# Conditioned transformer layer with two attention branches and a convolutional MLP

A Trainium2 kernel in Tile, and a series of changes to it. Each change is traced through the code, then its result is given.

The kernel forms adaptive-norm factors, projects the normalised input for two attention families, and interleaves attention units with filler matmul work; fp32 operands are split into F32R high and low parts and multiplied in three matmuls. The attention output is projected, gated and added to `x`, and the result `x1` is normalised again for the MLP. The MLP's up projection runs 22 tiles (`NF`), each with seven block products combined by DVE sums in `c`, and a depthwise convolution helper `conv` works on channel tiles of length `S`. The down projection runs 22 iterations for each of two sequence halves, accumulating in eight PSUM banks. Tile derives all semaphores from tile accesses, and rings of slots per tag (`raw`, `w2`, `s`, `ws`, `c`, `u`) bound how far loads and splits run ahead.

## The inputs

The reference program's inputs, by name, type and shape:

~~~text
x: float32 [1, 1024, 1024]
c: float32 [1, 1024]
positions: int32 [1, 1024]
w_ada: float32 [1, 1024, 6144]
b_ada: float32 [1, 6144]
g_attn_norm: float32 [1, 1024]
w_in: float32 [1, 1024, 1952]
g_q_latent: float32 [1, 256]
g_kv_latent: float32 [1, 128]
w_q_up: float32 [1, 256, 768]
w_kv_up: float32 [1, 128, 1024]
g_mla_q: float32 [1, 96]
g_mla_k: float32 [1, 96]
g_ca_q: float32 [1, 64]
g_ca_k: float32 [1, 64]
rel_bias: float32 [1, 8, 257]
w_out: float32 [1, 1024, 1024]
g_mlp_norm: float32 [1, 1024]
w_up: float32 [1, 1024, 5632]
conv_w: float32 [1, 3, 5632]
conv_b: float32 [1, 5632]
w_down: float32 [1, 2816, 1024]
~~~

## The kernel

This version passes the check below. Parts that the changes do not touch are left out, as marked.

~~~python
import math
from contextlib import ExitStack
import numpy as np
import concourse.bacc as bacc
import concourse.bass as bass
import concourse.tile as tile
from concourse import mybir
from concourse.bass_utils import run_bass_kernel_spmd
from concourse.masks import make_identity
F32 = mybir.dt.float32
F32R = mybir.dt.float32r
F16 = mybir.dt.float16
BF16 = mybir.dt.bfloat16
I32 = mybir.dt.int32
AF = mybir.ActivationFunctionType
ALU = mybir.AluOpType
AX = mybir.AxisListType
PSUM = bass.MemoryType.PSUM
MUL, ADD, SUB, MIN, MAX = ALU.mult, ALU.add, ALU.subtract, ALU.min, ALU.max
P = 128
D = 1024
S = 1024
NT = S // P
ND = D // P
FF = 2816
NF = FF // P
EPS = 1e-6
BIG = 1e30
QR, KVR, ROPE, NOPE, VD = 256, 128, 32, 64, 64
QK = NOPE + ROPE
HD = 64
NM = QR + KVR + ROPE
GRP = 2
GSTEP, LAG = 2, 4
DEPTH = 3
OFF_S, OFF_P, OFF_V = 400, 200, 200
P_BUFS, HL_BUFS, PT_BUFS, TB = 3, 3, 3, 1
MODE_C = "1111"
MODE_M = "1111"
PSCALE, VSCALE = 2.0 ** 15, 2.0 ** 14
R_CA, R_MLA = 1.9, 0.5
C_C, C_GA, C_GM, C_B, C_GQL, C_GKL = 0, 8, 16, 24, 72, 74
C_CAQ, C_CAK, C_MQ, C_MK = 75, 76, 77, 78
C_INV, C_RQ, C_RK = 79, 95, 127
C_RB = 159
C_CV = 167
NC_PACK = C_CV + 44 * 4
TWO_PI = 2.0 * math.pi
MAGIC = 12582912.0
def _grid(x, q):
    return round(x / q) * q
def layer_kernel(ctx, tc, I, out):
    nc = tc.nc
    pe, act, dve, pool, sp = nc.tensor, nc.scalar, nc.vector, nc.gpsimd, nc.sync
    def f32(ap):
        return ap.bitcast(F32)
    def scale_pool(o, i, s):
        pool.tensor_scalar(o, i, s, 1.0, op0=MUL, op1=MUL)
    def hi_of(eng, o, i):
        if eng == "a":
            act.activation(o, i, AF.Copy)
        elif eng == "p":
            pool.tensor_scalar(o, i, 1.0, 0.0, op0=MUL, op1=ADD)
        else:
            dve.tensor_copy(o, i)
    def lo_of(eng, o, i, hi):
        (pool if eng == "p" else dve).tensor_tensor(o, i, f32(hi), op=SUB)
    cst = ctx.enter_context(tc.tile_pool(name="cst", bufs=1))
    dram = ctx.enter_context(tc.tile_pool(name="dram", bufs=1, space=bass.MemoryType.DRAM))
    oT_d = dram.tile([ND, P, S], F32, name="oT_d")
    part_d = dram.tile([NT, P, D], F32, name="part_d")
    ga_d = dram.tile([P, D], F32, name="ga_d")
    x1_d = dram.tile([NT, P, D], F32, name="x1_d")
    g_d = dram.tile([NF, P, S], F32, name="g_d")
    pk = cst.tile([P, NC_PACK], F32, name="pk")
    sp.dma_start(pk[:], I["pack"])
    pos_i = cst.tile([P, NT], I32, name="pos_i")
    ident = cst.tile([P, P], F32, name="ident")
    make_identity(nc, ident)
    ones = cst.tile([P, P], F32, name="ones")
    pool.memset(ones[:], 1.0)
    nhalf = cst.tile([P, 1], F32, name="nhalf")
    pool.memset(nhalf[:], -0.5)
    modT = cst.tile([P, 4, ND], F32, name="modT")
    cs = cst.tile([P, ND], F32, name="cs")
    act.activation(cs[:], pk[:, C_C:C_C + ND], AF.Silu)
    gk_ca = cst.tile([P, 1], F32, name="gk_ca")
    dve.scalar_tensor_tensor(gk_ca[:], pk[:, C_CAQ:C_CAQ + 1], -(HD ** -0.5),
                             pk[:, C_CAK:C_CAK + 1], op0=MUL, op1=MUL)
    gk_m = cst.tile([P, 1], F32, name="gk_m")
# ... lines 91 to 93 left out
    def rsqrt_mean(r, ss, n, cols=None):
        sc = ss if cols is None else ss[:, cols]
        pool.tensor_scalar(sc, sc, 1.0 / n, EPS, op0=MUL, op1=ADD)
        pool.tensor_tensor(r, ss, nhalf[:].to_broadcast(list(r.shape)), op=ALU.pow)
    right = tc.tile_pool(name="hw", bufs=1, side="right")
    hw = right.__enter__()
    att_pg = tc.tile_pool(name="apg", bufs=1, side="left")
    apg = att_pg.__enter__()
    tabq = apg.tile([P, NT, 64], F32, name="tabq")
    tabk = apg.tile([P, NT, 64], F32, name="tabk")
    kr = apg.tile([P, NT, ROPE], F32, name="kr")
    ssr = cst.tile([P, NT], F32, name="ssr")
    psA = tc.tile_pool(name="psA", bufs=1, space=PSUM)
    ps = psA.__enter__()
    startp = tc.tile_pool(name="start", bufs=1, side="left")
    st = startp.__enter__()
    def rtile(name, shape=(P, 512), dt=F32):
        return apg.tile(list(shape), dt, name=name, tag="R", bufs=4)
    def qtile(name):
        return apg.tile([P, 512], F32, name=name, tag="sq", bufs=2)
    def atile(name):
        return apg.tile([P, 256], F32, name=name, tag="A", bufs=3)
    def pgtile(shape, dt, name):
        return apg.tile(shape, dt, name=name, tag="pg", bufs=6)
    def gemm3(pt, pairs, start=True, stop=True):
        n = len(pairs)
        for i, (sh, sl, mh, ml) in enumerate(pairs):
            pe.matmul(pt, sh, mh, start=(start and i == 0), stop=False)
            pe.matmul(pt, sh, ml, start=False, stop=False)
            pe.matmul(pt, sl, mh, start=False, stop=(stop and i == n - 1))
    trail = []
    def gemm3_f(pt, pairs, step=GSTEP):
        n, w = len(pairs), pt.shape[-1]
        for i0 in range(0, n, step):
            part = pairs[i0:i0 + step]
            if len(trail) > LAG:
                with tc.issue_after(trail[-1 - LAG]):
                    gemm3(pt, part, i0 == 0, i0 + step >= n)
            else:
                gemm3(pt, part, i0 == 0, i0 + step >= n)
            yield 3 * len(part) * max(107, w / 2.4 + 2.5)
    def load_w(name, src, ncol, he="a", ssw=None):
        tiles = []
        for k in range(ND):
            if ncol <= 256:
                w = hw.tile([P, 2, 256], F32R, name=f"{name}s{k}", tag="ws", bufs=16)
                hi, lo = w[:, 0, :ncol], w[:, 1, :ncol]
            else:
                wh = hw.tile([P, 512], F32R, name=f"{name}h{k}", tag="ws", bufs=16)
                wl = hw.tile([P, 512], F32R, name=f"{name}l{k}", tag="ws", bufs=16)
                hi, lo = wh[:, :ncol], wl[:, :ncol]
            for c0 in range(0, ncol, 256):
                c = slice(c0, min(c0 + 256, ncol))
                raw = hw.tile([P, 256], F32, name=f"{name}r{k}_{c0}", tag="wr", bufs=3)
                rw = raw[:, :c.stop - c0]
                sp.dma_start(rw, src[:, k, c])
                if ssw is not None:
                    junk = qtile(f"{name}j{k}")
                    act.activation(junk[:, :c.stop - c0], rw, AF.Square, accum_out=ssw[:, k:k + 1])
                hi_of(he, hi[:, c], rw)
                lo_of("p", lo[:, c], rw, hi[:, c])
            tiles.append((hi, lo))
        return tiles
    xs = []
    ssx = cst.tile([P, NT], F32, name="ssx")
    rx = cst.tile([P, NT], F32, name="rx")
    for t in range(NT):
        xt = pgtile([P, D], F32, f"x{t}") if t < 4 else st.tile([P, D], F32, name=f"x{t}", tag="x", bufs=4)
# ... lines 162 to 164 left out
    def load_ada(d):
        w = st.tile([P, ND, 2, P], F32, name=f"adaw_{d}", tag="wa", bufs=2)
        sp.dma_start(w[:], I["w_ada_a"][d])
        wada.append(w)
    load_ada(0)
    for t in range(NT):
        xt = xs[t]
        junk = st.tile([P, D], mybir.dt.bfloat16, name=f"xj{t}", tag="hv", bufs=2)
# ... lines 173 to 175 left out
    def mod_transpose(src, k, h, row, pspool, psum_tag, pb, hpool, tag, tmp, nbuf, veng, leng):
        pt = pspool.tile([P, 512], F32, name=f"ht_ps{row}_{k}_{h}", tag=psum_tag, bufs=pb)
        for j in range(4):
            pe.transpose(pt[:, j * P:(j + 1) * P], src(j), ident[:])
        pg = hpool.tile([P, 2, 512], F32R, name=f"hT{row}_{k}_{h}", tag=tag, bufs=nbuf)
        a, b = modT[:, row, k:k + 1], modT[:, row + 1, k:k + 1]
        act.activation(pg[:, 0], pt[:], AF.Identity, scale=a, bias=b)
        v = tmp.tile([P, 512], F32, name=f"hv{row}_{k}_{h}", tag="hv", bufs=2)
        if veng == "a":
            act.activation(v[:], pt[:], AF.Identity, scale=a, bias=b)
        else:
            dve.tensor_scalar(v[:], pt[:], a, b, op0=MUL, op1=ADD)
        (dve if leng == "v" else pool).tensor_tensor(pg[:, 1], v[:], f32(pg[:, 0]), op=SUB)
        return pg
    hT = {}
    wqk = load_w("wq0_", I["w_qk"][0], 256)
    qk0 = [ps.tile([P, 1024], F32, name=f"qk0_{i}", tag="S", bufs=2) for i in range(2)]
    for d in range(ND):
# ... lines 194 to 196 left out
        acc = apg.tile([P, 2, P], F32, name=f"adacc_{d}", tag="A", bufs=3)
# ... lines 198 to 200 left out
        pt = ps.tile([P, 512], F32, name=f"p_ada{d}", tag="mm", bufs=2)
        for i in range(2):
            pe.matmul(pt[:, i:i + 1], acc[:, i, :], ones[:, 0:1], start=True, stop=True)
        tmp = cst.tile([P, 1], F32, name=f"adat{d}", tag="adat", bufs=2)
        dve.tensor_scalar(tmp[:], pt[:, 0:1], pk[:, C_B + 8 + d:C_B + 9 + d], 1.0, op0=ADD, op1=ADD)
        dve.tensor_tensor(modT[:, 0, d:d + 1], tmp[:], pk[:, C_GA + d:C_GA + d + 1], op=MUL)
        dve.tensor_tensor(modT[:, 1, d:d + 1], pt[:, 1:2], pk[:, C_B + d:C_B + d + 1], op=ADD)
        for h in range(2):
# ... lines 209 to 215 left out
    def rope_tables():
        sp.dma_start(pos_i[:], I["pos"])
        buf = [st.tile([P, 8, NT, 16], F32, name=f"rt{i}", tag="x", bufs=4) for i in range(8)]
        cnt = [0]
        def T():
            cnt[0] += 1
            return buf[(cnt[0] - 1) // 8][:, (cnt[0] - 1) % 8]
        def rnd(src, q):
            o = T()
            dve.tensor_scalar(o, src, q, MAGIC, op0=MUL, op1=ADD)
            dve.tensor_scalar(o, o, MAGIC, None, op0=SUB)
            return o
        def fma(n, c, b):
            o = T()
            dve.scalar_tensor_tensor(o, n, c, b, op0=MUL, op1=ADD)
            return o
        p1 = _grid(TWO_PI, 2.0 ** -9)
        p2 = _grid(TWO_PI - p1, 2.0 ** -21)
        p3 = TWO_PI - p1 - p2
        def reduce(src):
            n = rnd(src, 1.0 / TWO_PI)
            r = fma(n, -p1, src)
            r = fma(n, -p2, r)
            return fma(n, -p3, r)
        pf = cst.tile([P, NT], F32, name="pf")
        dve.tensor_copy(pf[:], pos_i[:])
        ang = T()
        dve.tensor_tensor(ang, pf[:].unsqueeze(2).to_broadcast([P, NT, 16]),
                          pk[:, C_INV:C_INV + 16].unsqueeze(1).to_broadcast([P, NT, 16]), op=MUL)
        nh = rnd(ang, 2.0 ** -20)
        rem = fma(nh, -(2.0 ** 20), ang)
        nm = rnd(rem, 2.0 ** -8)
        lo = fma(nm, -(2.0 ** 8), rem)
        tot = reduce(lo)
        for n, w in ((nh, 2.0 ** 20), (nm, 2.0 ** 8)):
            c = w - round(w / TWO_PI) * TWO_PI
            c1 = _grid(c, 2.0 ** -9)
# ... lines 253 to 259 left out
        pi_s = 3.1415925
        sn, cn, cl, c2, cl2 = T(), T(), T(), T(), T()
        dve.tensor_scalar(cl, tot, pi_s, -pi_s, op0=MIN, op1=MAX)
        act.activation(sn, cl, AF.Sin)
        dve.tensor_scalar(c2, tot, math.pi / 2, None, op0=ADD)
        dve.tensor_scalar(cl2, reduce(c2), pi_s, -pi_s, op0=MIN, op1=MAX)
        act.activation(cn, cl2, AF.Sin)
        for tab, c0 in ((tabq, C_RQ), (tabk, C_RK)):
            for half, trig in ((0, cn), (1, sn)):
                for j in range(2):
                    o = half * 32 + j * 16
                    dve.tensor_tensor(tab[:, :, o:o + 16], trig,
                                      pk[:, c0 + j * 16:c0 + j * 16 + 16].unsqueeze(1)
                                      .to_broadcast([P, NT, 16]), op=MUL)
    rope_tables()
    startp.__exit__(None, None, None)
    att = tc.tile_pool(name="att", bufs=1, side="left", reuse_waits="tile")
    at = att.__enter__()
    vscale = {}
    def pow2_scale(nm, ssw, b2, n, fac):
        t = cst.tile([P, 3, ND], F32, name=f"vs{nm}")
        dve.tensor_tensor(t[:, 0, :n], ssw, b2, op=MUL)
        pt = ps.tile([P, 512], F32, name=f"vsp{nm}", tag="mm", bufs=2)
        pe.matmul(pt[:, :n], ones[:], t[:, 0, :n], start=True, stop=True)
        dve.tensor_reduce(t[:, 1, 0:1], pt[:, :n], axis=AX.X, op=ADD)
        dve.tensor_scalar(t[:, 1, 0:1], t[:, 1, 0:1], fac, 1e-30, op0=MUL, op1=ADD)
        pool.tensor_tensor(t[:, 1, 1:2], t[:, 1, 0:1], nhalf[:], op=ALU.pow)
        ab = cst.tile([P, 2], F32, name=f"vab{nm}")
        dve.tensor_scalar(t[:, 2, 0:1].bitcast(I32), t[:, 1, 1:2].bitcast(I32), 0x7F800000, None, op0=ALU.bitwise_and)
        dve.reciprocal(t[:, 2, 1:2], t[:, 2, 0:1])
        dve.tensor_scalar(t[:, 2, 1:2], t[:, 2, 1:2], 1.0001, None, op0=MUL)
        dve.tensor_scalar(t[:, 2, 1:2].bitcast(I32), t[:, 2, 1:2].bitcast(I32), 0x7F800000, None, op0=ALU.bitwise_and)
        dve.tensor_scalar(ab[:, 0:1], t[:, 2, 0:1], VSCALE, None, op0=MUL)
        dve.tensor_scalar(ab[:, 1:2], t[:, 2, 1:2], 1.0 / (VSCALE * PSCALE), None, op0=MUL)
        return ab[:, 0:1], ab[:, 1:2]
    hb = cst.tile([P, ND], F32, name="hb")
    dve.tensor_tensor(hb[:], modT[:, 1, :], modT[:, 1, :], op=MUL)
    hb2 = cst.tile([P, ND], F32, name="hb2")
    dve.tensor_tensor(hb2[:], modT[:, 0, :], modT[:, 0, :], op=MUL)
    dve.scalar_tensor_tensor(hb[:], hb[:], 1.0 / D, hb2[:], op0=MUL, op1=ADD)
    gb2 = cst.tile([P, 1], F32, name="gb2")
    dve.tensor_tensor(gb2[:], pk[:, C_GKL:C_GKL + 1], pk[:, C_GKL:C_GKL + 1], op=MUL)
    def qk_norm(src_psum, nm, qn, j0):
        raw = rtile(f"raw{nm}")
        act.activation(raw[:], src_psum, AF.Copy)
        sq = qtile(f"sq{nm}")
        act.activation(sq[:], raw[:], AF.Square)
        ss = cst.tile([P, 8], F32, name=f"ss{nm}", tag="ss", bufs=4)
        r = cst.tile([P, 8], F32, name=f"r{nm}", tag="rr", bufs=4)
        dve.tensor_reduce(ss[:], sq[:].rearrange("p (a b) -> p a b", a=8), axis=AX.X, op=ADD)
        rsqrt_mean(r[:], ss[:], HD)
        pool.tensor_tensor(qn[:, j0:j0 + 2, :].rearrange("p t (a b) -> p (t a) b", a=4),
                           raw[:].rearrange("p (a b) -> p a b", a=8),
                           r[:].unsqueeze(2).to_broadcast([P, 8, HD]), op=MUL)
    def proj2(pt, t0, w, ncol):
        for i in range(2):
            h, j = divmod(t0 + i, 4)
            sl = slice(j * P, (j + 1) * P)
            yield from gemm3_f(pt[:, i * ncol:(i + 1) * ncol],
                               [(hT[k, h][:, 0, sl], hT[k, h][:, 1, sl]) + w[k] for k in range(ND)])
    qns, vts = {}, {}
    def f_qk(p):
        w = load_w(f"wq{p}_", I["w_qk"][p], 256)
        for h in range(2):
            qns[p, h] = pgtile([P, 4, 256], F32, f"qn{p}_{h}")
        for t in range(0, NT, 2):
            pt = ps.tile([P, 512], F32, name=f"ipq{p}_{t}", tag="mm", bufs=2)
            yield from proj2(pt, t, w, 256)
            qk_norm(pt[:], f"{p}_{t}", qns[p, t // 4], t % 4)
    def f_v(pp):
        ssw = cst.tile([P, ND], F32, name=f"ssw{pp}")
# ... lines 331 to 333 left out
        for t in range(0, NT, 2):
            h, j = divmod(t, 4)
            if j == 0:
                for i in range(2):
                    vts[2 * pp + i, h] = apg.tile([P, 4, 2, 2, 64], F16, name=f"v{2 * pp + i}_{h}", tag="v16", bufs=6)
            pt = ps.tile([P, 512], F32, name=f"ipv{pp}_{t}", tag="mm", bufs=2)
            yield from proj2(pt, t, w, 256)
            for i in range(2):
                vt = vts[2 * pp + i, h][:, j:j + 2]
                src = pt[:].rearrange("p (t q a b) -> p t q a b", t=2, q=2, a=2)[:, :, i]
                act.activation(vt[:, :, :, 0, :], src, AF.Copy, scale=sc)
                dve.scalar_tensor_tensor(vt[:, :, :, 1, :], src, sc, vt[:, :, :, 0, :], op0=MUL, op1=SUB)
    for h in range(2):
        qns[0, h] = pgtile([P, 4, 256], F32, f"qn0_{h}")
        for j in range(0, 4, 2):
            qk_norm(qk0[h][:, j * 256:(j + 2) * 256], f"0_{4 * h + j}", qns[0, h], j)
    def f_ada():
        for m in (2, 3, 4):
            for n in range(4):
# ... lines 353 to 365 left out
                pt = ps.tile([P, 512], F32, name=f"p_ada{m}_{n}", tag="mm", bufs=2)
                if m == 2:
                    gate_bcast(pt[:, :256], acc, c0, 256, atile)
                    g = atile(f"gab{n}")
                    act.activation(g[:], pt[:, :256], AF.Copy)
                    sp.dma_start(ga_d[:, n * 256:(n + 1) * 256], g[:])
                else:
                    for i in range(2):
                        pe.matmul(pt[:, i:i + 1], acc[:, i * P:(i + 1) * P], ones[:, 0:1], start=True, stop=True)
                    act.activation(modT[:, 3 if m == 3 else 2, 2 * n:2 * n + 2], pt[:, 0:2], AF.Copy)
                yield 0
        b = pk[:, C_B + 24:C_B + 40].rearrange("p (a b) -> p a b", a=2)
# ... lines 378 to 380 left out
    def gate_bcast(pt, acc, c0, w, alloc):
        br = alloc(f"brow{c0}")
        sp.dma_start(br[0:1, :w], I["b_ada"][:, c0:c0 + w])
        dve.tensor_tensor(acc[0:1, :w], acc[0:1, :w], br[0:1, :w], op=ADD)
        pe.matmul(pt, ones[:], acc[:, :w], start=True, stop=True)
    latT = {}
    def rope_apply(o, x, tab, t, nh, tmp):
        a = tmp[:, 0:nh * 32].rearrange("p (a b) -> p a b", a=nh)
        b = tmp[:, nh * 32:2 * nh * 32].rearrange("p (a b) -> p a b", a=nh)
        ct = tab[:, t:t + 1, 0:32].to_broadcast([P, nh, 32])
        sn = tab[:, t:t + 1, 32:64].to_broadcast([P, nh, 32])
        pool.tensor_tensor(a, x, ct, op=MUL)
        pool.tensor_tensor(b, x, sn, op=MUL)
        pool.tensor_tensor(o[:, :, 0:16], a[:, :, 0:16], b[:, :, 16:32], op=SUB)
        pool.tensor_tensor(o[:, :, 16:32], a[:, :, 16:32], b[:, :, 0:16], op=ADD)
    def f_m():
        w = load_w("wm_", I["w_m"], NM)
        lat = {}
        for t in range(NT):
            h, j = divmod(t, 4)
            sl = slice(j * P, (j + 1) * P)
            pt = ps.tile([P, 512], F32, name=f"mp_{t}", tag="mm", bufs=2)
            yield from gemm3_f(pt[:, :NM], [(hT[k, h][:, 0, sl], hT[k, h][:, 1, sl]) + w[k] for k in range(ND)])
            raw = rtile(f"lat_{t}")
            act.activation(raw[:, :NM], pt[:, :NM], AF.Copy)
            sq = qtile(f"msq_{t}")
            ss = cst.tile([P, 2], F32, name=f"mss_{t}", tag="ss", bufs=4)
            r = cst.tile([P, 2], F32, name=f"mr_{t}", tag="rr", bufs=4)
            act.activation(sq[:, :QR], raw[:, :QR], AF.Square, accum_out=ss[:, 0:1])
            act.activation(sq[:, QR:QR + KVR], raw[:, QR:QR + KVR], AF.Square, accum_out=ss[:, 1:2])
            act.activation(sq[:, QR + KVR:NM], raw[:, QR + KVR:NM], AF.Square, accum_out=ssr[:, t:t + 1])
            pool.tensor_scalar(ss[:, 0:1], ss[:, 0:1], 1.0 / QR, EPS, op0=MUL, op1=ADD)
            rsqrt_mean(r[:], ss[:], KVR, cols=slice(1, 2))
            pool.tensor_scalar(raw[:, :QR], raw[:, :QR], r[:, 0:1], 1.0, op0=MUL, op1=MUL)
            pool.tensor_scalar(raw[:, QR:QR + KVR], raw[:, QR:QR + KVR], r[:, 1:2], 1.0, op0=MUL, op1=MUL)
            rope_apply(kr[:, t:t + 1, :], raw[:, QR + KVR:NM].unsqueeze(1), tabk, t, 1, raw[:, NM:NM + 64])
            lat[t] = raw
            if j == 3:
                for b in range(3):
                    ptt = ps.tile([P, 512], F32, name=f"lt_ps{h}_{b}", tag="T", bufs=TB)
                    for jj in range(4):
                        pe.transpose(ptt[:, jj * P:(jj + 1) * P], lat[4 * h + jj][:, b * P:(b + 1) * P], ident[:])
                    pg = pgtile([P, 2, 512], F32R, f"latT{h}_{b}")
                    gain = pk[:, C_GQL + b:C_GQL + b + 1]
                    act.activation(pg[:, 0], ptt[:], AF.Copy, scale=gain)
                    dve.scalar_tensor_tensor(pg[:, 1], ptt[:], gain, f32(pg[:, 0]), op0=MUL, op1=SUB)
                    latT[b, h] = pg
                    yield 436
    G = {}
    def g4(shape, dt, name):
        return G["4"].tile(shape, dt, name=name, tag="G4", bufs=8)
    def g3(shape, dt, name):
        return G["3"].tile(shape, dt, name=name, tag="G3", bufs=16)
    mq, mk, mv = {}, {}, {}
    def f_up(gr):
        if gr == 0:
            right.__exit__(None, None, None)
            for i in "4v3":
                G["cm" + i] = tc.tile_pool(name="gp" + i, bufs=1, side="right", reuse_waits="tile")
# ... lines 440 to 450 left out
        ssw = cst.tile([P, 1], F32, name=f"sswm{gr}")
# ... lines 452 to 459 left out
        for t in range(NT):
            h, j = divmod(t, 4)
            sl = slice(j * P, (j + 1) * P)
            if t % 2 == 0:
                mq[gr, t // 2] = g3([P, 2, 4, QK], F32, f"qn{gr}_{t}")
                mk[gr, t // 2] = g3([P, 2, 4, QK], F32, f"kn{gr}_{t}")
                mv[gr, t // 2] = G["v"].tile([P, 2, 4, 2, 64], F16, name=f"vt{gr}_{t}", tag="Gv", bufs=8)
            pt = ps.tile([P, 512], F32, name=f"qu{gr}_{t}", tag="mm", bufs=2)
            yield from gemm3_f(pt[:, :384], [(latT[k, h][:, 0, sl], latT[k, h][:, 1, sl], wq[k][:, 0, :384], wq[k][:, 1, :384])
                                for k in range(2)])
            raw = rtile(f"uqr{gr}_{t}")
            act.activation(raw[:, :384], pt[:, :384], AF.Copy)
            sq = qtile(f"usq{gr}_{t}")
            act.activation(sq[:, :384], raw[:, :384], AF.Square)
            ss = cst.tile([P, 4], F32, name=f"uss{gr}_{t}", tag="ss", bufs=4)
            r = cst.tile([P, 4], F32, name=f"ur{gr}_{t}", tag="rr", bufs=4)
# ... lines 476 to 478 left out
            dve.tensor_tensor(q_t, raw[:, :384].rearrange("p (a b) -> p a b", a=4),
                              r[:].unsqueeze(2).to_broadcast([P, 4, QK]), op=MUL)
            rope_apply(q_t[:, :, NOPE:], q_t[:, :, NOPE:], tabq, t, 4, raw[:, 0:256])
            pt = ps.tile([P, 512], F32, name=f"ku{gr}_{t}", tag="mm", bufs=2)
            yield from gemm3_f(pt[:], [(latT[2, h][:, 0, sl], latT[2, h][:, 1, sl], wk[:, 0], wk[:, 1])])
            p4 = pt[:].rearrange("p (a b) -> p a b", a=4)
            raw = rtile(f"kraw{gr}_{t}")
            r3 = raw[:, :256].rearrange("p (a b) -> p a b", a=4)
            act.activation(r3, p4[:, :, 0:NOPE], AF.Copy)
            v_t = mv[gr, t // 2][:, t % 2]
            act.activation(v_t[:, :, 0, :], p4[:, :, NOPE:], AF.Copy, scale=sc)
            dve.scalar_tensor_tensor(v_t[:, :, 1, :], p4[:, :, NOPE:], sc, v_t[:, :, 0, :], op0=MUL, op1=SUB)
            s3 = raw[:, 256:512].rearrange("p (a b) -> p a b", a=4)
            act.activation(s3, r3, AF.Square)
            ss = cst.tile([P, 4], F32, name=f"kss{gr}_{t}", tag="ss", bufs=4)
            r = cst.tile([P, 4], F32, name=f"kr{gr}_{t}", tag="rr", bufs=4)
            dve.tensor_reduce(ss[:], s3, axis=AX.X, op=ADD)
            pool.tensor_tensor(ss[:], ss[:], ssr[:, t:t + 1].to_broadcast([P, 4]), op=ADD)
            rsqrt_mean(r[:], ss[:], QK)
            k_t = mk[gr, t // 2][:, t % 2]
            dve.tensor_tensor(k_t[:, :, 0:NOPE], r3, r[:].unsqueeze(2).to_broadcast([P, 4, NOPE]), op=MUL)
            pool.tensor_tensor(k_t[:, :, NOPE:], kr[:, t:t + 1, :].to_broadcast([P, 4, ROPE]),
                               r[:].unsqueeze(2).to_broadcast([P, 4, ROPE]), op=MUL)
    def load_wo(k0, n, he, le):
        ws = []
        for k in range(k0, k0 + 4):
            raw = qtile(f"wor{k}_{n}")
            sl = slice(n * 512, (n + 1) * 512)
            sp.dma_start(raw[:], I["w_out"][k * P:(k + 1) * P, sl])
            w = g4([P, 2, 512], F32R, f"wo{k}_{n}")
            hi_of(he, w[:, 0], raw[:])
            lo_of(le, w[:, 1], raw[:], w[:, 0])
            ws.append(w)
        return ws
    def f_oca():
        for n in range(2):
            ws = load_wo(4, n, "a", "p")
            for t in range(NT):
                lo = rtile(f"cl{t}_{n}", (P, 4, P), F32R)
# ... lines 518 to 521 left out
                pt = ps.tile([P, 512], F32, name=f"oc{t}_{n}", tag="mm", bufs=2)
                yield from gemm3_f(pt[:], [(hi[:, k], lo[:, k], ws[k][:, 0], ws[k][:, 1]) for k in range(4)])
                o = qtile(f"co{t}_{n}")
                act.activation(o[:], pt[:], AF.Copy)
                sp.dma_start(part_d[t][:, n * 512:(n + 1) * 512], o[:])
    def qk_page(src, name, rows, tag, bufs, gain):
        pt = ps.tile([P, 512], F32, name=f"{name}_ps", tag="T", bufs=TB)
        for j in range(4):
            pe.transpose(pt[:rows, j * P:(j + 1) * P], src(j), ident[:])
        pg = at.tile([P, 2, 512], F32R, name=name, tag=tag, bufs=bufs)
        if gain is None:
            act.activation(pg[:rows, 0], pt[:rows], AF.Copy)
            dve.tensor_tensor(pg[:rows, 1], pt[:rows], f32(pg[:rows, 0]), op=SUB)
        else:
            act.activation(pg[:rows, 0], pt[:rows], AF.Copy, scale=gain)
            dve.scalar_tensor_tensor(pg[:rows, 1], pt[:rows], gain, f32(pg[:rows, 0]), op0=MUL, op1=SUB)
        return pg
    class Unit:
        def __init__(u, nm, base, rows, pages, vst, g, band, bias, odd, dst_d, vs):
            u.nm, u.base, u.rows, u.pages, u.vst, u.g = nm, base, rows, pages, vst, g
            u.band, u.bias, u.odd, u.dst_d, u.vs = band, bias, odd, dst_d, vs
            u.pt = {}
        def scores(u, i):
# ... lines 545 to 549 left out
            rsum = cst.tile([P, 1], F32, name=f"rs{nm}", tag="rsum", bufs=4)
            ri = cst.tile([P, 1], F32, name=f"ri{nm}", tag="ri", bufs=4)
            with tc.high_priority(offset=OFF_S):
                s = ps.tile([P, 1024], F32, name=f"s{nm}", tag="S", bufs=2)
# ... lines 554 to 568 left out
                m = cst.tile([P, 1], F32, name=f"m{nm}", tag="m", bufs=4)
                if u.band:
# ... lines 571 to 573 left out
                    if n > 256:
                        m0 = cst.tile([P, 1], F32, name=f"m0{nm}", tag="m0", bufs=4)
# ... lines 576 to 585 left out
                if n <= 640:
                    pr = at.tile([P, 640], F32, name=f"P{nm}", tag="P", bufs=P_BUFS)
# ... lines 588 to 590 left out
            with tc.high_priority(offset=OFF_P):
# ... lines 592 to 594 left out
                for x, (p0, p1) in enumerate(pieces):
                    w = p1 - p0
                    hl = at.tile([P, 1280], F16, name=f"hl{nm}_{x}", tag="HL", bufs=HL_BUFS)
# ... lines 598 to 610 left out
                    tt = at.tile([P, 10, P], F16, name=f"PT{nm}_{x}", tag="PT", bufs=PT_BUFS)
# ... lines 612 to 614 left out
        def values(u, i):
            if i % 4 == 0:
                u.pv = ps.tile([P, 512], F32, name=f"pv{u.nm}_{u.g}", tag="pv", bufs=1)
            c = slice((i % 4) * P, (i % 4 + 1) * P)
            todo = [(lo + j, tt[:, h * nk + j, :]) for tt, lo, nk in u.pt[i] for j in range(nk) for h in range(2)]
            with tc.high_priority(offset=OFF_V):
# ... lines 621 to 623 left out
                if i % 4 == 3:
                    sb = at.tile([P, 512], F32, name=f"sb{u.nm}_{u.g}", tag="sb", bufs=1)
                    dst = at.tile([P, 512], F32, name=f"o{u.nm}_{u.g}", tag="o", bufs=1)
                    r0, r1 = (slice(64, 128), slice(0, 64)) if u.odd else (slice(0, 64), slice(64, 128))
                    inv = vscale[u.vs][1]
                    act.activation(sb[r0], u.pv[r1], AF.Copy, scale=inv[r1])
                    dve.scalar_tensor_tensor(dst[r0], u.pv[r0], inv[r0], sb[r0], op0=MUL, op1=ADD)
                    sp.dma_start(u.dst_d[r0, u.g * 512:(u.g + 1) * 512], dst[r0])
# ... lines 632 to 634 left out
    def load_bias(hd):
        b = apg.tile([P, 256], F32, name=f"bias{hd}", tag="bias", bufs=2)
        sp.dma_start(b[:], I["bias"][hd])
        dve.tensor_scalar(b[:], b[:], pk[:, C_RB + hd:C_RB + hd + 1], -1.0, op0=SUB, op1=MUL)
        dve.memset(b[0:64, 192:256], BIG)
        biases[hd] = b
    pages = {}
    def ca_unit(p, g, o):
        def prep():
            if g == 0:
                load_bias(2 * p + o)
            if o == 0:
                q = qk_page(lambda j: qns[p, g][:, j, 0:128], f"q{p}_{g}", P, "Q", 2, None)
                k = qk_page(lambda j: qns[p, g][:, j, 128:256], f"k{p}_{g}", P, "K", 3, gk_ca[:])
                pages["c", p, g] = (q, k)
# ... lines 650 to 659 left out
        def prep():
            q = qk_page(lambda j: mq[gr, (4 * g + j) // 2][:, j % 2, hh, :], f"mq{gr}{hh}_{g}", QK, "Q", 2, None)
            k = qk_page(lambda j: mk[gr, (4 * g + j) // 2][:, j % 2, hh, :], f"mk{gr}{hh}_{g}", QK, "K", 3, gk_m[:QK])
            pages[gr, hh, g] = (q, k)
# ... lines 664 to 692 left out
    def need(keys):
        for k in keys:
            while k not in done:
                fill_step()
                if not fillers:
                    break
    debt = [0.0]
    def pace(cost, ratio):
        debt[0] += cost * ratio
        while debt[0] > 0:
            c = fill_step()
            if c is None:
                debt[0] = 0.0
                return
            debt[0] -= c
# ... lines 708 to 731 left out
    gbp = tc.tile_pool(name="gB", bufs=1, side="right", reuse_waits="tile")
    gb = gbp.__enter__()
    xpool = tc.tile_pool(name="xp", bufs=1, side="left", reuse_waits="tile")
    xp = xpool.__enter__()
    psB = tc.tile_pool(name="psB", bufs=1, space=PSUM, reuse_waits="tile")
    ps2 = psB.__enter__()
    gmbc = xp.tile([P, D], F32, name="gmbc")
    hpl = tc.tile_pool(name="h2p", bufs=1, side="left", reuse_waits="tile")
    h2p = hpl.__enter__()
    tbp = tc.tile_pool(name="tb", bufs=1, side="left", reuse_waits="tile")
    tb = tbp.__enter__()
    B, v0, hpools = {}, {}, [h2p]
    def mod_T(k, h):
        pt = ps2.tile([P, 512], F32, name=f"ht_ps2_{k}_{h}", tag="hT", bufs=2)
        for j in range(4):
            pe.transpose(pt[:, j * P:(j + 1) * P], xn2[4 * h + j][:, k * P:(k + 1) * P], ident[:])
        v = tb.tile([P, 512], F32, name=f"hv2_{k}_{h}", tag="v", bufs=11)
        act.activation(v[:], pt[:], AF.Identity, scale=modT[:, 2, k:k + 1], bias=modT[:, 3, k:k + 1])
        return v
    def bpage(nm, k, v, le):
        pg = hpools[-1].tile([P, 2, 512], F32R, name=f"{nm}_{k}")
        hi_of("a", pg[:, 0], v[:])
        lo_of(le, pg[:, 1], v[:], pg[:, 0])
        B[nm, k] = pg
    ss2 = cst.tile([P, NT], F32, name="ss2")
    r2 = cst.tile([P, NT], F32, name="r2")
    xn2 = {}
    gabc = gb.tile([P, D], F32, name="gabc")
    sp.dma_start(gabc[:], ga_d[:])
    for t in range(NT):
        lo = gb.tile([P, 4, P], F32R, name=f"ol{t}", tag="ol", bufs=3)
        hi = gb.tile([P, 4, P], F32R, name=f"oh{t}", tag="oh", bufs=3)
# ... lines 764 to 766 left out
        x1 = tb.tile([P, D], F32, name=f"x1_{t}", tag="x1", bufs=8)
        sp.dma_start(x1[:], I["x"][t * P:(t + 1) * P, :])
        pa = gb.tile([P, D], F32, name=f"pa{t}", tag="pa", bufs=3)
        sp.dma_start(pa[:], part_d[t])
        pt = ps2.tile([P, 1024], F32, name=f"op{t}", tag="op", bufs=3)
# ... lines 772 to 775 left out
        dve.tensor_tensor(pa[:], pa[:], gabc[:], op=MUL)
        (dve if t % 2 or t > 5 else pool).tensor_tensor(x1[:], x1[:], pa[:], op=ADD)
        sp.dma_start(x1_d[t], x1[:])
        act.activation(pa[:], x1[:], AF.Square, accum_out=ss2[:, t:t + 1])
        rsqrt_mean(r2[:, t:t + 1], ss2[:, t:t + 1], D)
        xn2[t] = x1
        (dve if t > 5 else pool).tensor_scalar(x1[:], x1[:], r2[:, t:t + 1], 1.0, op0=MUL, op1=MUL)
        if t % 4 == 3:
            h = t // 4
# ... lines 785 to 790 left out
    bp2 = tc.tile_pool(name="bp2", bufs=1, side="right", reuse_waits="tile")
    hpools.append(bp2.__enter__())
    mlp0 = tc.tile_pool(name="mlp0", bufs=1, side="right", reuse_waits="tile")
    mp = {"a": mlp0.__enter__()}
    MB = {"raw": 3, "w2": 2, "s": 5, "ws": 5, "c": 2, "u": 2}
    def mt(tag, shape, name, dt=F32):
        return mp["a" if tag in ("raw", "w2") else "b"].tile(list(shape), dt, name=name, tag=tag, bufs=MB[tag])
    def split(src, nm, tag="ws"):
        w = mt(tag, [P, 2, 512], nm, F32R)
        hi_of("a", w[:, 0], src)
        lo_of("p", w[:, 1], src, w[:, 0])
        return w
    def product(pt, w, b):
        for k in range(4):
            sh, sl = w[:, 0, k * P:(k + 1) * P], w[:, 1, k * P:(k + 1) * P]
            pg = B[b, k]
            pe.matmul(pt, sh, pg[:, 0], start=(k == 0), stop=False)
            pe.matmul(pt, sh, pg[:, 1], start=False, stop=False)
            pe.matmul(pt, sl, pg[:, 0], start=False, stop=(k == 3))
    def ff_head(j, p1, p2):
        raw = []
        for i in range(2):
            r = mt("raw", [P, D], f"wu{i}_{j}")
            sp.dma_start(r[:], I["w_up"][i * NF + j].rearrange("p k m -> p (k m)"))
            raw.append(r)
        product(p1, split(raw[0][:, :512], f"wa{j}", "w2"), "b11")
        product(p2[:, :512], split(raw[0][:, 512:], f"wb{j}", "w2"), "b21")
        return raw, p1, p2
    pre = ps2.tile([P, 1024], F32, name="op_0", tag="op", bufs=3)
    head = ff_head(0, pre[:, :512], pre[:, 512:])
    pc = mt("raw", [P, D], "p12_0")
    act.activation(pc[:], pre[:], AF.Copy)
    head = (head[0], pc[:, :512], pc[:, 512:])
    for k in range(4):
        b12, b22 = mod_T(k, 1), mod_T(k + 4, 1)
        t3 = tb.tile([P, 512], F32, name=f"t3_{k}", tag="v", bufs=11)
        dve.tensor_tensor(t3[:], b22[:], b12[:], op=SUB)
        bpage("t3", k, t3, "v")
        dve.tensor_tensor(b12[:], b12[:], v0[k][:], op=SUB)
        bpage("t1", k, b12, "v")
        bpage("b22", k, b22, "v")
        dve.tensor_tensor(b22[:], b22[:], b12[:], op=SUB)
        bpage("t2", k, b22, "v")
        dve.tensor_tensor(v0[k + 4][:], v0[k + 4][:], b22[:], op=SUB)
        bpage("t4", k, v0[k + 4], "v")
    tbp.__exit__(None, None, None)
    psB.__exit__(None, None, None)
    mlp = tc.tile_pool(name="mlp", bufs=1, side="right", reuse_waits="tile")
    mp["b"] = mlp.__enter__()
    psC = tc.tile_pool(name="psC", bufs=1, space=PSUM, reuse_waits="tile")
    ps3 = psC.__enter__()
    def bank(tag, name, n=1):
        return ps3.tile([P, n * 512], F32, name=name, tag=tag, bufs=1)
    def gate_row():
        def load(k):
            ws = [mt("s", [P, 512], f"adaw5_{k}{h}") for h in range(2)]
            for h in range(2):
                c = 5 * D + h * 512
                sp.dma_start(ws[h][:], I["w_ada"][k * P:(k + 1) * P, c:c + 512])
            return ws
        nxt = load(0)
        yield
# ... lines 853 to 862 left out
        for h in range(2):
            acc = gmbc[:, h * 512:(h + 1) * 512]
            pt = bank("G", f"p_gm{h}")
            gate_bcast(pt[:], acc, 5 * D + h * 512, 512, lambda n: mt("s", [P, 512], n))
            act.activation(acc, pt[:], AF.Copy)
    def conv(c, ch):
        cv = C_CV + 4 * ch
        u = mt("u", [P, S], f"u{ch}")
        act.activation(u[:], c, AF.Identity, scale=pk[:, cv + 2:cv + 3], bias=pk[:, cv + 3:cv + 4])
        dve.scalar_tensor_tensor(u[:, 1:], c[:, :S - 1], pk[:, cv + 1:cv + 2], u[:, 1:], op0=MUL, op1=ADD)
        dve.scalar_tensor_tensor(u[:, 2:], c[:, :S - 2], pk[:, cv:cv + 1], u[:, 2:], op0=MUL, op1=ADD)
        return u
    def ff_tile(j, head):
        raw, p1, p2 = head
        a11, a12, a21, a22 = raw[0][:, :512], raw[0][:, 512:], raw[1][:, :512], raw[1][:, 512:]
        p5, p6, p34 = bank("p5", f"p5_{j}"), bank("p6", f"p6_{j}"), bank("p34", f"p34_{j}", 2)
        c = mt("c", [P, 7, 512], f"c{j}")
        if j:
            act.activation(c[:, 0], p1, AF.Copy)
        t3 = mt("s", [P, 512], f"ws3_{j}")
        dve.tensor_tensor(t3[:], a11, a21, op=SUB)
        p7 = p2[:, 512:] if j else bank("p1", "p7_0")[:]
        product(p7, split(t3[:], f"wc{j}"), "t3")
        dve.tensor_tensor(a21, a21, a22, op=ADD)
        dve.tensor_tensor(a11, a21, a11, op=SUB)
        product(p6[:], split(a11, f"wd_{j}"), "t2")
        dve.tensor_tensor(c[:, 6], c[:, 0] if j else p1, p6[:], op=ADD)
        if j:
            dve.tensor_tensor(c[:, 0::5][:, 0:2], c[:, 0::6][:, 0:2], p2[:].rearrange("p (a b) -> p a b", a=2), op=ADD)
        else:
            dve.tensor_tensor(c[:, 0], p1, p2, op=ADD)
            dve.tensor_tensor(c[:, 5], c[:, 6], p7, op=ADD)
        product(p5[:], split(a21, f"we{j}"), "t1")
        dve.tensor_tensor(c[:, 3:5], c[:, 5:7], p5[:].unsqueeze(1).to_broadcast([P, 2, 512]), op=ADD)
        product(p34[:, 512:], split(a22, f"wf{j}"), "t4")
        dve.tensor_tensor(a12, a12, a11, op=SUB)
        product(p34[:, :512], split(a12, f"wg{j}"), "b22")
        dve.tensor_tensor(c[:, 1:3], c[:, 4:6], p34[:].rearrange("p (a b) -> p a b", a=2), op=ADD)
# ... lines 901 to 907 left out
    for j in range(NF):
        if j:
            head = ff_head(j, bank("p1", f"p1_{j}")[:], bank("p27", f"p27_{j}", 2)[:])
        ff_tile(j, head)
        if j >= 2:
            next(gr_gen, None)
    for h in range(2):
        wide = [bank(n, f"dn{n}_{h}", 2) for n in ("p27", "p34")]
        pts = [[w[:, :512], w[:, 512:]] for w in wide]
        for x in (("p1", "p6"), ("p5", "G")):
            pts.append([bank(n, f"dn{n}_{h}")[:] for n in x])
        for j in range(NF):
            raw = mt("raw", [P, D], f"wd{h}_{j}")
            sp.dma_start(raw[:], I["w_down"][j * P:(j + 1) * P, :])
            dve.tensor_tensor(raw[:], raw[:], gmbc[:], op=MUL)
            w = [split(raw[:, n * 512:(n + 1) * 512], f"wds{h}_{j}{n}") for n in range(2)]
            gr = mt("s", [P, 512], f"gr{h}_{j}")
            sp.dma_start(gr[:], g_d[j][:, h * 512:(h + 1) * 512])
            g = mt("w2", [P, 2, 512], f"g{h}_{j}", F32R)
            hi_of("a", g[:, 0], gr[:])
            lo_of("v", g[:, 1], gr[:], g[:, 0])
            for t in range(4):
                sh, sl = g[:, 0, t * P:(t + 1) * P], g[:, 1, t * P:(t + 1) * P]
                for n in range(2):
                    pe.matmul(pts[t][n], sh, w[n][:, 0], start=(j == 0), stop=False)
                    pe.matmul(pts[t][n], sh, w[n][:, 1], start=False, stop=False)
                    pe.matmul(pts[t][n], sl, w[n][:, 0], start=False, stop=(j == NF - 1))
        for t in range(4):
            xt = mt("u", [P, D], f"xo{h}{t}")
            sp.dma_start(xt[:], x1_d[4 * h + t])
            for n in range(2):
# ... lines 939 to 947 left out
def _inputs(a):
    f = lambda n: np.ascontiguousarray(a[n][0])
    def cols(v):
        return np.ascontiguousarray(v.reshape(-1, P).T)
    def pad(v):
        o = np.zeros((P, 1), v.dtype)
        o[:v.shape[0], 0] = v
        return o
    def rep(v):
        return np.broadcast_to(v[None, :], (P, v.shape[0]))
# ... lines 958 to 964 left out
    pack = np.concatenate([
        cols(a["c"][0]), cols(f("g_attn_norm")), cols(f("g_mlp_norm")), cols(f("b_ada")),
        cols(f("g_q_latent")), cols(f("g_kv_latent")),
        np.tile(f("g_ca_q"), 2)[:, None], np.tile(f("g_ca_k"), 2)[:, None],
# ... lines 969 to 990 left out
def build(arrays):
    nc = bacc.Bacc("TRN2", target_bir_lowering=False, num_devices=1)
    I = {k: nc.dram_tensor(k, v.shape, mybir.dt.from_np(v.dtype), kind="ExternalInput").ap()
         for k, v in arrays.items()}
    out = nc.dram_tensor("out_0_dram", (S, D), F32, kind="ExternalOutput").ap()
    with tile.TileContext(nc, schedule_with_timeline_sim=True) as tc, ExitStack() as ctx:
        layer_kernel(ctx, tc, I, out)
    return nc
def kernel(x, c, positions, w_ada, b_ada, g_attn_norm, w_in, g_q_latent, g_kv_latent, w_q_up, w_kv_up,
           g_mla_q, g_mla_k, g_ca_q, g_ca_k, rel_bias, w_out, g_mlp_norm, w_up, conv_w, conv_b, w_down):
    arrays = _inputs({k: np.asarray(v) for k, v in locals().items()})
    nc = build(arrays)
    r = run_bass_kernel_spmd(nc, [arrays], core_ids=[0])
    return r.results[0]["out_0_dram"].reshape(1, S, D)
~~~

## The check

Each version is built for the chip and then run in the instruction-level simulator with its race detector on. The run must end, and the outputs must be finite and agree with the reference within bounds. A version can fail by a data race (a PSUM bank conflict among them), a semaphore race, a deadlock, NaN or inf, wrong values, a read of memory that it has not written, or a refusal by the build. The simulator fills memory that was never written with NaN and refuses most reads of bytes that still belong to an earlier tile. Tile gives a tile its slot at its first write; tiles of one tag take their slots in the order in which the code first writes them, while other ready work may be reordered; a deadlock over slots is found when the kernel is built.

## Change 1, to the kernel above

~~~diff
--- before.py
+++ after.py
@@ -877,8 +877,7 @@
         a11, a12, a21, a22 = raw[0][:, :512], raw[0][:, 512:], raw[1][:, :512], raw[1][:, 512:]
         p5, p6, p34 = bank("p5", f"p5_{j}"), bank("p6", f"p6_{j}"), bank("p34", f"p34_{j}", 2)
         c = mt("c", [P, 7, 512], f"c{j}")
-        if j:
-            act.activation(c[:, 0], p1, AF.Copy)
+        act.activation(c[:, 0], p1, AF.Copy)
         t3 = mt("s", [P, 512], f"ws3_{j}")
         dve.tensor_tensor(t3[:], a11, a21, op=SUB)
         p7 = p2[:, 512:] if j else bank("p1", "p7_0")[:]
@@ -886,11 +885,11 @@
         dve.tensor_tensor(a21, a21, a22, op=ADD)
         dve.tensor_tensor(a11, a21, a11, op=SUB)
         product(p6[:], split(a11, f"wd_{j}"), "t2")
-        dve.tensor_tensor(c[:, 6], c[:, 0] if j else p1, p6[:], op=ADD)
+        dve.tensor_tensor(c[:, 6], c[:, 0], p6[:], op=ADD)
         if j:
             dve.tensor_tensor(c[:, 0::5][:, 0:2], c[:, 0::6][:, 0:2], p2[:].rearrange("p (a b) -> p a b", a=2), op=ADD)
         else:
-            dve.tensor_tensor(c[:, 0], p1, p2, op=ADD)
+            dve.tensor_tensor(c[:, 0], c[:, 0], p2, op=ADD)
             dve.tensor_tensor(c[:, 5], c[:, 6], p7, op=ADD)
         product(p5[:], split(a21, f"we{j}"), "t1")
         dve.tensor_tensor(c[:, 3:5], c[:, 5:7], p5[:].unsqueeze(1).to_broadcast([P, 2, 512]), op=ADD)
@@ -923,7 +922,7 @@
             w = [split(raw[:, n * 512:(n + 1) * 512], f"wds{h}_{j}{n}") for n in range(2)]
             gr = mt("s", [P, 512], f"gr{h}_{j}")
             sp.dma_start(gr[:], g_d[j][:, h * 512:(h + 1) * 512])
-            g = mt("w2", [P, 2, 512], f"g{h}_{j}", F32R)
+            g = mt("ws", [P, 2, 512], f"g{h}_{j}", F32R)
             hi_of("a", g[:, 0], gr[:])
             lo_of("v", g[:, 1], gr[:], g[:, 0])
             for t in range(4):
~~~

The change makes `ff_tile` copy `p1` into `c[:, 0]` for every `j`, has the `j == 0` sums read that copy, and allocates the down-projection's `g` under tag `ws` instead of `w2`. Two things are to be checked: whether `c[:, 0]` holds `p1` at each read until its in-place update, and whether the five `ws` slots can serve two `w` tiles and `g` per iteration without a circular wait.

At `j == 0`, `p1` and `p2` are the halves of `pc`, an SBUF tile of tag `raw`; later they are views of the `p1` and `p27` banks. `act.activation(c[:, 0], p1, AF.Copy)` is now the first write of every `c`. `dve.tensor_tensor(c[:, 6], c[:, 0], p6[:], op=ADD)` reads that copy. Only after it is row 0 rewritten: from `c[:, 0]` and `p2` at `j == 0`, otherwise through `0::5` (rows 0 and 5) from `0::6` (rows 0 and 6). Tile orders each read after its write and each overwrite after earlier reads, so row 0 is `p1` until the in-place sum, and both branches leave `p1` plus the first 512 columns of `p2` there.

Each down iteration first-writes `w[0]`, `w[1]` and `g`, three of five `ws` slots. The next iteration's two `w` tiles take the other two, and its `g` waits for a slot of the current iteration. The current 24 matmuls read only that iteration's three tiles, all written already, so they free slots without needing anything later. `g` has `split`'s shape `[P, 2, 512]`, so slots keep their size.

Verdict: it passes the check.

Result: the version passed the check.

## Change 2, to the kernel above

~~~diff
--- before.py
+++ after.py
@@ -384,15 +384,15 @@
         dve.tensor_tensor(acc[0:1, :w], acc[0:1, :w], br[0:1, :w], op=ADD)
         pe.matmul(pt, ones[:], acc[:, :w], start=True, stop=True)
     latT = {}
-    def rope_apply(o, x, tab, t, nh, tmp):
+    def rope_apply(o, x, tab, t, nh, tmp, eng=pool):
         a = tmp[:, 0:nh * 32].rearrange("p (a b) -> p a b", a=nh)
         b = tmp[:, nh * 32:2 * nh * 32].rearrange("p (a b) -> p a b", a=nh)
         ct = tab[:, t:t + 1, 0:32].to_broadcast([P, nh, 32])
         sn = tab[:, t:t + 1, 32:64].to_broadcast([P, nh, 32])
-        pool.tensor_tensor(a, x, ct, op=MUL)
-        pool.tensor_tensor(b, x, sn, op=MUL)
-        pool.tensor_tensor(o[:, :, 0:16], a[:, :, 0:16], b[:, :, 16:32], op=SUB)
-        pool.tensor_tensor(o[:, :, 16:32], a[:, :, 16:32], b[:, :, 0:16], op=ADD)
+        eng.tensor_tensor(a, x, ct, op=MUL)
+        eng.tensor_tensor(b, x, sn, op=MUL)
+        eng.tensor_tensor(o[:, :, 0:16], a[:, :, 0:16], b[:, :, 16:32], op=SUB)
+        eng.tensor_tensor(o[:, :, 16:32], a[:, :, 16:32], b[:, :, 0:16], op=ADD)
     def f_m():
         w = load_w("wm_", I["w_m"], NM)
         lat = {}
@@ -923,7 +923,7 @@
             w = [split(raw[:, n * 512:(n + 1) * 512], f"wds{h}_{j}{n}") for n in range(2)]
             gr = mt("s", [P, 512], f"gr{h}_{j}")
             sp.dma_start(gr[:], g_d[j][:, h * 512:(h + 1) * 512])
-            g = mt("w2", [P, 2, 512], f"g{h}_{j}", F32R)
+            g = mt("ws", [P, 2, 512], f"g{h}_{j}", F32R)
             hi_of("a", g[:, 0], gr[:])
             lo_of("v", g[:, 1], gr[:], g[:, 0])
             for t in range(4):
~~~

The change gives `rope_apply` an `eng` parameter, defaulting to `pool`, that issues its four operations, and allocates the down-projection's `g` under tag `ws` instead of `w2`. Two things are to be checked: whether every call of `rope_apply` issues its operations on an engine that can access their operands, and whether the `ws` ring's five slots can hold both `w` tiles and `g` until their matmuls finish.

The two printed calls, in `f_m` and `f_up`, pass six arguments, so `eng` takes its default, and `pool` was bound to `nc.gpsimd` at the top of `layer_kernel`. The four lines therefore issue the same instructions over the same operands as the kernel above. In `f_m` those are `kr`, `tabk` and `raw`, all from the SBUF pool `apg`; the scratch `raw[:, NM:NM + 64]` ends at column 480 of 512. The Trainium skill's PSUM page bars GpSimd from PSUM, and no PSUM tile is among them. The products into `a` and `b` precede the two writes of `o`, and Tile keeps that order where `o` is also `x`.

In the down projection, `mt("ws", ...)` draws `g` from `mlp`, whose ring has `"ws": 5`. An iteration fills three slots: both `split` results, then `g`. Two remain for the following iteration's `w` tiles; its `g` waits until one of the three is released. A release follows all readers, here 24 matmuls over `t`, `n` and three terms, whose `ws` operands are that iteration's own. The wait points only backwards, and every tile stays until its matmuls finish.

Verdict: it passes the check.

Result: the version passed the check.

## Change 3, to the kernel above

~~~diff
--- before.py
+++ after.py
@@ -290,7 +290,7 @@
         dve.tensor_scalar(t[:, 2, 1:2], t[:, 2, 1:2], 1.0001, None, op0=MUL)
         dve.tensor_scalar(t[:, 2, 1:2].bitcast(I32), t[:, 2, 1:2].bitcast(I32), 0x7F800000, None, op0=ALU.bitwise_and)
         dve.tensor_scalar(ab[:, 0:1], t[:, 2, 0:1], VSCALE, None, op0=MUL)
-        dve.tensor_scalar(ab[:, 1:2], t[:, 2, 1:2], 1.0 / (VSCALE * PSCALE), None, op0=MUL)
+        dve.tensor_scalar(ab[:, 1:2], t[:, 2, 1:2], 1.0 / VSCALE, None, op0=MUL)
         return ab[:, 0:1], ab[:, 1:2]
     hb = cst.tile([P, ND], F32, name="hb")
     dve.tensor_tensor(hb[:], modT[:, 1, :], modT[:, 1, :], op=MUL)
@@ -384,7 +384,7 @@
         dve.tensor_tensor(acc[0:1, :w], acc[0:1, :w], br[0:1, :w], op=ADD)
         pe.matmul(pt, ones[:], acc[:, :w], start=True, stop=True)
     latT = {}
-    def rope_apply(o, x, tab, t, nh, tmp):
+    def rope_apply(o, x, tab, t, nh, tmp, eng=pool):
         a = tmp[:, 0:nh * 32].rearrange("p (a b) -> p a b", a=nh)
         b = tmp[:, nh * 32:2 * nh * 32].rearrange("p (a b) -> p a b", a=nh)
         ct = tab[:, t:t + 1, 0:32].to_broadcast([P, nh, 32])
~~~

The change sets the second factor returned by `pow2_scale` from `1.0 / VSCALE` instead of `1.0 / (VSCALE * PSCALE)`, and adds to `rope_apply` an `eng` parameter that its body does not use. Two things are to be checked: whether `inv` in `values` cancels every scale factor carried into `u.pv`, and whether all callers of `rope_apply` get the engine they need from its unchanged body.

`pow2_scale` masks `t[:, 1, 1:2]` to a power of two s, and `t[:, 2, 1:2]` becomes 1/s after the reciprocal, the factor 1.0001 and the second mask. The first returned factor is s times `VSCALE`, 2^14. The second was 1/s over `VSCALE * PSCALE`, that is 2^29; it is now 1/s over 2^14. In `values`, `inv = vscale[u.vs][1]` scales both row halves of `u.pv`, in the ACT copy into `sb` and the DVE sum into `dst`. The diff leaves the operands of `u.pv` alone, and the kernel above is correct with 2^29, so `u.pv` still carries `PSCALE` beside the V factor. `inv` cancels only the latter.

`dst` is thus 2^15 = 32768 times too large. The output projection is linear, and `x1` adds the gated result to `x`. The stored `x1_d` is read back into `xt` for the final sum, past the second normalisation, so the output carries the error.

Both printed calls of `rope_apply` pass six arguments, and its body still names `pool` four times. The unused `eng` alters no instruction there; the values fail through `inv`.

Verdict: it gives wrong values.

Result: the version gave wrong values.

~~~text
output 0 (1, 1024, 1024): relative error 6.392e+03 (under 2e-2 is asked for); farthest at (0, 996, 359): 2157120.0 for 92.12908172607422
~~~
